# A change to a kernel

A Trainium2 kernel in raw Bass. Each change is traced through the code before it is run; then its result is given, and at the end why.

## The inputs

From the reference program:

~~~python
D_MODEL = 1024
BATCH = 1
SEQ = 2048
DEPTH = 1
DEC_BATCH = 1
DEC_SEQ = 64
PAST_LEN = 256
CHUNK = 64
N_META = 16
HEAD_DIM = 64
SWA_HEADS = 8
SWA_KV_HEADS = 2
SWA_GROUP = SWA_HEADS // SWA_KV_HEADS
WINDOW = 128
WINDOW_CHUNKS = WINDOW // CHUNK
DIFF_HEADS = 4
DIFF_V_DIM = 2 * HEAD_DIM
SWA_Q_W = SWA_HEADS * HEAD_DIM
SWA_KV_W = SWA_KV_HEADS * HEAD_DIM
DIFF_QK_W = DIFF_HEADS * 2 * HEAD_DIM
DIFF_V_W = DIFF_HEADS * DIFF_V_DIM
PROJ_W = SWA_Q_W + 2 * SWA_KV_W + 2 * DIFF_QK_W + DIFF_V_W
MIX_W = SWA_Q_W + DIFF_V_W
D_FF = -(-8 * D_MODEL // (3 * 256)) * 256
ROPE_THETA = 10000.0
NORM_EPS = 1e-6
Q_BLOCK = 128
ATTN_SCALE = HEAD_DIM ** -0.5
kernel_name = 'hymba_swa_sink_diff_attn_stream_step'
_drawn_inputs = setup_inputs
def setup_inputs(seed: int = 0) -> dict:
    key = jax.random.key(seed)
    ks = jax.random.split(key, 24)
    nrm = jax.random.normal
    f32 = jnp.float32
    swa_rows = min(WINDOW, PAST_LEN)
    return {
        'x_prompt': nrm(ks[0], (BATCH, SEQ, D_MODEL), f32),
        'x_sample': nrm(ks[1], (DEC_BATCH, DEC_SEQ, D_MODEL), f32),
        'cache_swa_k': nrm(ks[2], (DEPTH, DEC_BATCH, N_META + swa_rows, SWA_KV_HEADS, HEAD_DIM), f32),
        'cache_swa_v': nrm(ks[3], (DEPTH, DEC_BATCH, N_META + swa_rows, SWA_KV_HEADS, HEAD_DIM), f32),
        'cache_diff_k': nrm(ks[4], (DEPTH, DEC_BATCH, N_META + PAST_LEN, DIFF_HEADS, 2, HEAD_DIM), f32),
        'cache_diff_v': nrm(ks[5], (DEPTH, DEC_BATCH, N_META + PAST_LEN, DIFF_HEADS, DIFF_V_DIM), f32),
        'meta_tokens': nrm(ks[6], (N_META, D_MODEL), f32),
        'norm_mix_g': 1.0 + 0.02 * nrm(ks[7], (DEPTH, D_MODEL), f32),
        'w_in': nrm(ks[8], (DEPTH, D_MODEL, PROJ_W), f32) * D_MODEL ** -0.5,
        'attn_sinks': 0.5 * nrm(ks[9], (DEPTH, SWA_HEADS), f32),
        'lambda_q1': 0.1 * nrm(ks[10], (DEPTH, HEAD_DIM), f32),
        'lambda_k1': 0.1 * nrm(ks[11], (DEPTH, HEAD_DIM), f32),
        'lambda_q2': 0.1 * nrm(ks[12], (DEPTH, HEAD_DIM), f32),
        'lambda_k2': 0.1 * nrm(ks[13], (DEPTH, HEAD_DIM), f32),
        'subln_g': 1.0 + 0.02 * nrm(ks[14], (DEPTH, DIFF_V_DIM), f32),
        'w_out': nrm(ks[15], (DEPTH, MIX_W, D_MODEL), f32) * MIX_W ** -0.5,
        'norm_ffn_g': 1.0 + 0.02 * nrm(ks[16], (DEPTH, D_MODEL), f32),
        'w_gate': nrm(ks[17], (DEPTH, D_MODEL, D_FF), f32) * D_MODEL ** -0.5,
        'w_up': nrm(ks[18], (DEPTH, D_MODEL, D_FF), f32) * D_MODEL ** -0.5,
        'w_down': nrm(ks[19], (DEPTH, D_FF, D_MODEL), f32) * D_FF ** -0.5,
        'final_norm_g': 1.0 + 0.02 * nrm(ks[20], (D_MODEL,), f32),
    }
def setup_inputs(seed=0):
    import zlib
    import numpy as np
    out = dict(_drawn_inputs(seed))
    spreads = {}
    factors = {'attn_sinks': 26.12,
     'lambda_q1': 8.0,
     'subln_g': 5.259,
     'norm_ffn_g': 4.312,
     'final_norm_g': 8.667}
    for name, (base, spread) in spreads.items():
        noise = np.random.default_rng([zlib.crc32(name.encode()), seed]).standard_normal(out[name].shape)
        drawn = base * np.exp(spread * noise) if base else spread * noise
        out[name] = __import__('jax').numpy.asarray(drawn.astype(out[name].dtype))
    for name, factor in factors.items():
        out[name] = (out[name] * factor).astype(out[name].dtype)
    return out
~~~

## The kernel

This version passes the check below. Parts that the changes do not touch are left out, as marked.

~~~python
import math
from contextlib import ExitStack
import numpy as np
import concourse.bass as bass
from concourse import mybir
f32 = mybir.dt.float32
f16 = mybir.dt.float16
bf16 = mybir.dt.bfloat16
i32 = mybir.dt.int32
ACT = mybir.ActivationFunctionType
ALU = mybir.AluOpType
AX = mybir.AxisListType
RMAX = bass.bass_isa.ReduceOp.max
P = 128
D = 1024
KC = D // P
SEQ = 2048
META = 16
DEC = 64
# ... lines 20 to 23 left out
GRP = HS // KVS
HDIF = 4
HC = 2 * HDIF
VD = 2 * HD
# ... lines 28 to 31 left out
PROJ = 2304
NT = SEQ // P
TS = NT
NTT = NT + 1
# ... lines 36 to 40 left out
NKT = NT + 4
VW = VD + 1
# ... lines 43 to 45 left out
        self.nc, self.dram, self.ctx, self.sems = nc, dram, ctx, []
    def sb(self, name, shape, dt, ctx=None):
        return (ctx or self.ctx).enter_context(self.nc.sbuf_tensor(name, shape, dt))
# ... lines 49 to 51 left out
        self.sems.append(self.nc.alloc_semaphore(name=name))
# ... lines 53 to 64 left out
def pow2(nc, link, out, field, tmp_f, tmp_i, src_f, mult, add, lo=1.0, hi=254.0):
# ... lines 66 to 76 left out
 S_O, S_OA, S_OD, S_F7, S_NAI, S_EG) = range(34)
# ... lines 78 to 96 left out
        self.bank, self.before = {}, {}
# ... lines 98 to 113 left out
def phase_project(g, KV, WHL, K1, VH, VL):
    nc, dram = g.nc, g.dram
    with ExitStack() as ctx:
# ... lines 117 to 143 left out
        W32 = KV[:, 0:2 * KC * PROJ].bitcast(f32).rearrange("p (k n) -> p k n", k=KC)
# ... lines 145 to 166 left out
        at = (3 + NKT + 8) * HC * P + HC * (HD + 2)
# ... lines 168 to 173 left out
        SP = [g.ps(f"ws_ps{n}", [P, 512], f32, ctx) for n in range(2)]
# ... lines 175 to 177 left out
        col = lambda c: SC[:, c:c + 1]
# ... lines 179 to 192 left out
        s_ok, e_ok, pl_ok, av_ok, d_step, f_step, o_out = (
# ... lines 194 to 198 left out
        w_in = [s(f"w_chunk_in{k}") for k in range(KC)]
# ... lines 200 to 209 left out
        rows = lambda j: slice(tile_at(j) * P, (tile_at(j) + 1) * P)
        z_stores = lambda j: 16 * (0 if j < 0 else 8 + 2 * j + (2 if j == NT else 0))
        INIT = 17
        with nc.Block() as block:
# ... lines 214 to 369 left out
            def _(pool):
# ... lines 371 to 374 left out
                def rstd(j):
                    pool.wait_ge(stat_ok, j + 1)
                    nc.gpsimd.tensor_tensor(ST[:, 1:2], ST[:, 0:1], ST[:, 5:6], ALU.add).then_inc(pool_step, 1)
                    pool.wait_ge(pool_step, 2 * j + 1)
                    nc.gpsimd.tensor_tensor(ST[:, 2:3], ST[:, 1:2], ST[:, 4:5], ALU.pow).then_inc(pool_step, 1)
                    pool.wait_ge(pool_step, 2 * j + 2)
                    pool.wait_ge(lo_ok, j)
                    nc.gpsimd.tensor_tensor(ST[:, 3:4], ST[:, 2:3], ST[:, 6:7], ALU.mult).then_inc(rs_ok, 1)
# ... lines 383 to 704 left out
            def _(act):
# ... lines 706 to 811 left out
                def exps(j, u):
                    S = SP[u % 2][:, :].rearrange("p (h n) -> p h n", h=GRP)
# ... lines 814 to 1076 left out
                keep_busy(64)
LAG = 3
# ... lines 1079 to 1084 stand in the diff
META_LO = slice(META_ROWS - META, META_ROWS)
class Unit:
    def __init__(self, k, g, c, kind, blocks, rows, parts, cols, buf):
        self.k, self.g, self.c, self.kind, self.blocks, self.rows, self.parts, self.cols, self.buf = (
# ... lines 1089 to 1091 left out
        self.index, self.stage, self.n, self.h = index, stage, n, h
# ... lines 1093 to 1136 left out
        self.units, self.first, self.last = [], [], {}
# ... lines 1138 to 1177 left out
        self.at = [[] for _ in range(self.K)]
# ... lines 1179 to 1222 left out
        return self.first.index(k) if k in self.first[1:-1] else None
def phase_differential(g, WHL, K1, VH, VL):
    nc, dram = g.nc, g.dram
    plan = DiffPlan()
    units, groups, K = plan.units, plan.groups, plan.K
    with ExitStack() as ctx:
# ... lines 1229 to 1250 left out
        SP = [g.ps(f"ds_ps{n}", [P, 512], f32, ctx) for n in range(2)]
        OP = [g.ps(f"do_ps{c}", [P, 2, 512], f32, ctx) for c in range(2)]
        SC = g.SC
        col = lambda c: SC[:, c:c + 1]
# ... lines 1255 to 1265 left out
        n_stages = len(plan.stage_first) - 1
# ... lines 1267 to 1271 left out
        with nc.Block() as block:
            @block.sync
            def _(sp):
                def load_q1(stage):
                    gr = groups[4 * stage]
                    for q in range(gr.nq):
                        r = (gr.tile0 + q) * P
                        sp.dma_start(Q1[stage % 2][:, :, q * P:(q + 1) * P],
                                     g.q1[r:r + P, :].rearrange("p (h n) -> p h n", n=P)).then_inc(q_in[stage % 2], 16)
                def load_ql(stage):
                    gr = groups[4 * stage]
                    for q in range(gr.nq):
                        r = (gr.tile0 + q) * P
                        sp.dma_start(QL[stage % 2][:, q, :, 0:HD], g.ql[r:r + P, :].rearrange("p (h d) -> p h d", d=HD))\
                            .then_inc(ql_in[stage % 2], 16)
# ... lines 1287 to 1299 left out
                for stage in range(n_stages):
                    for h in range(HDIF):
                        if h == HDIF - 1 and stage + 2 < n_stages:
                            sp.wait_ge(s_ok, plan.stage_first[stage + 1])
                            load_q1(stage + 2)
                            sp.wait_ge(t2_ok, 4 * stage + 4)
                            if stage == 0:
# ... lines 1307 to 1312 stand in the diff
            @block.gpsimd
            def _(pool):
# ... lines 1315 to 1486 left out
            def _(pe):
# ... lines 1488 to 1508 left out
                def scores(u):
# ... lines 1510 to 1514 left out
                    if u.k in plan.stage_first:
                        stage = plan.stage_first.index(u.k)
# ... lines 1517 to 1532 left out
                def values(u):
# ... lines 1534 to 1537 left out
                    first = u.k == plan.first[gr.index] or u.k - 1 == plan.last[gr.index, 0]
# ... lines 1539 to 1583 left out
PAIRS = FF // (2 * P)
NORM_BEHIND = 2
ORDER = (0, 4, 1, 5, 2, 6, 3, 7, 16, 8, 12, 9, 13, 10, 14, 11, 15)
Q0 = 9
HALF = (4 * P, 4 * P + DEC // 2)
NC7 = 7 * KC // 2
A_HALF1 = 4 * P + DEC
STEPS = 14
(F_G, F_GI, F_ACT, F_CU, F_D, F_YI) = range(6)
# ... lines 1593 to 1598 left out
D_PAIRS = PAIRS - 1
# ... lines 1600 to 1602 left out
(X1, X2, X3, X4) = range(4)
def down_slots():
    def phase(first, second):
        for tp in (0, 2):
# ... lines 1607 to 1612 left out
SLOTS = down_slots()
# ... lines 1614 to 1621 left out
def norm_unit(q):
    if q < 8:
        return q // 2, q % 2
    return (4, 0) if q == 8 else (5 + (q - Q0) // 2, (q - Q0) % 2)
def turn_at(q, n):
    k = 2 * q + n - 5 if q < Q0 else 2 * (q - Q0) + n + 15
    if k < 0 or k == 15:
        return None
    return k // 4, k % 4
def turn_column(u):
# ... lines 1632 to 1644 stand in the diff
        SH, SL = (at16(48128, D), at16(29696, D)), (at16(49152, D), at16(30720, D))
        mt = lambda at: [at16(at + 1024 * n, KC * P).rearrange("p (k n) -> p k n", k=KC) for n in range(2)]
        MT = ((mt(50176), mt(52224)), (mt(31744), mt(33792)))
        NF = (at32(23552, D), at32(25600, D))
# ... lines 1649 to 1667 left out
        def temp(n, k, w):
            if n < PAIRS:
                return at32(42240 + 1024 * k, w)
            if (n - PAIRS) % 2 == 0:
                return at32(29696 + 576 * k, w)
            return at32((46080 + 576 * k) if k < 9 else (36032 + 576 * (k - 9)), w)
        SI = lambda n, w: temp(n, 0, w)
        P1 = lambda n, x, w: temp(n, 1 + x, w)
# ... lines 1676 to 1686 stand in the diff
        FE = g.sb("pair_fields", [P, 12], f32, ctx)
        FI = g.sb("pair_fields_int", [P, 6], i32, ctx)
        BK = [g.ps(f"bank{n}", [P, 512], f32, ctx) for n in range(8)]
        TM = [BK[4 + n][:, :].bitcast(f16) for n in range(2)]
# ... lines 1691 to 1693 left out
        col = lambda c: SC[:, c:c + 1]
        ps = lambda i, c: PS[:, i, c:c + 1]
        s = lambda n: g.sem("o_" + n)
        m_in, wo_hi, wo_lo, gb_in, wo_st, wo_back, rows_moved = (
            s(n) for n in ("mix_in", "w_out_hi", "w_out_lo", "gain_in", "w_out_stored", "w_out_back", "rows_moved"))
        x_in = [s(f"x_in{n}") for n in range(9)]
        w_in = [s(f"w_out_in{k}") for k in range(KC)]
# ... lines 1701 to 1708 left out
        (gu_max, gu_all, gu_sc, d_max, d_all, d_sc, ws_ok, gw_hi, gw_lo, d_hi, d_lo, y_ok, h_ok, step) = (
            s(n) for n in ("gu_max", "gu_max_all", "gu_scales", "down_max", "down_max_all", "down_scales", "weight_sums",
# ... lines 1711 to 1719 stand in the diff
        g_in, sq_ok, step_p, rs_ok, n_ok = (s(n) for n in ("gain_in", "squares", "pool_step", "rstd", "y_final"))
        stored = [s(f"stored{n}") for n in range(9)]
# ... lines 1722 to 1730 left out
        y_base = lambda e, i: 16 * i if e == 0 else 16 * PAIRS + 30 * i
# ... lines 1732 to 1746 left out
        def basis_region(tp, x):
            return hrow(8 + tp + (4 if x in (X3, X4) else 0))[:, half[1 if x in (X2, X4) else 0]]
        with nc.Block() as block:
            @block.sync
            def _(sp):
# ... lines 1752 to 1757 left out
                    sp.dma_start(M[og(q)], g.mix[t * P:(t + 1) * P, :]).then_inc(m_in, 16)
                def load_rows(q):
# ... lines 1760 to 1765 stand in the diff
                        sp.wait_ge(ws_ok, 4 * i - 1 + c)
                        sp.wait_ge(gw_lo, 7 * (i - 1) + (1, 6)[c])
# ... lines 1768 to 1775 left out
                def store_slot(i, j):
                    sp.wait_ge(gw_lo, 7 * i + j + 1)
                    sp.dma_start(g.gw[i, j], at16(SLOT_AT[j], 2048)).then_inc(gw_st[j], 16)
# ... lines 1779 to 1782 left out
                def slot_back(i, j):
# ... lines 1784 to 1790 left out
                    sp.dma_start(at16(SLOT_AT[j], 2048), g.gw[i, j]).then_inc(gw_back[j], 16)
                def down_back(i):
# ... lines 1793 to 1796 left out
                    else:
                        sp.wait_ge(y_ok, y_base(1, i - 1) + AFTER_B)
                    for h, V in enumerate((DH1, DL1)):
                        sp.dma_start(V, g.wd[i, h].rearrange("p (f n) -> p f n", f=2)).then_inc(d_back, 16)
                def quarter(i, n):
                    if n < 3:
                        sp.wait_ge(tl_ok, 4 * i)
# ... lines 1804 to 1806 left out
                    else:
                        sp.wait_ge(tl_ok, 4 * i + 1)
# ... lines 1809 to 1815 left out
                    else:
                        sp.dma_start(dram["y_sample"], hrow(t)[0:DEC, :]).then_inc(stored[hs(t)], 16)
# ... lines 1818 to 1824 stand in the diff
                        sp.dma_start(GB, g.gain_row.broadcast_to([P, D])).then_inc(gb_in, 16)
# ... lines 1826 to 1828 left out
                sp.wait_ge(wo_lo, KC)
# ... lines 1830 to 1841 left out
                sp.dma_start(GN, dram["final_norm_g"].broadcast_to([P, D])).then_inc(g_in, 16)
# ... lines 1843 to 1888 left out
                for i in range(1, PAIRS):
                    more, sums = i + 1 < PAIRS, i < D_PAIRS
# ... lines 1891 to 1904 left out
            def _(pool):
# ... lines 1906 to 1908 left out
                def rstd(q):
                    pool.wait_ge(sqo_ok, q + 1)
                    nc.gpsimd.tensor_tensor(ST[:, 1:2], ST[:, 0:1], ST[:, 5:6], ALU.add).then_inc(step_o, 1)
                    pool.wait_ge(step_o, 2 * q + 1)
                    nc.gpsimd.tensor_tensor(ST[:, 2:3], ST[:, 1:2], ST[:, 4:5], ALU.pow).then_inc(step_o, 1)
                    pool.wait_ge(step_o, 2 * q + 2)
                    pool.wait_ge(nf_ok, q)
                    nc.gpsimd.tensor_tensor(ST[:, 3:4], ST[:, 2:3], ST[:, 6:7], ALU.mult).then_inc(rso_ok, 1)
# ... lines 1917 to 1932 left out
                def max_gate_up(i):
                    pool.wait_ge(gu_max, i + 1)
                    nc.gpsimd.partition_all_reduce(ME[:, 0:2], ML[:, 0:2], P, RMAX).then_inc(gu_all, 1)
# ... lines 1936 to 1938 left out
                def weight_sums(i):
                    if i == 0:
                        pool.wait_ge(yo_ok, 2 * Q0)
                        pool.wait_ge(wo_st, 32)
# ... lines 1943 to 1948 stand in the diff
                    nc.gpsimd.tensor_tensor(XS[1], XS[3], quad(0, 0), ALU.subtract).then_inc(ws_ok, 1)
                    pool.wait_ge(ws_ok, 4 * i + 3)
                    nc.gpsimd.tensor_tensor(XS[2], quad(0, 1), XS[1], ALU.subtract).then_inc(ws_ok, 1)
                def down_sums(i, b):
                    if b:
                        pool.wait_ge(q_in[3], 16 * (i + 1))
                        pool.wait_ge(tw_ok, 4 * i + 3)
                        nc.gpsimd.tensor_tensor(TX, TZ, TX, ALU.subtract).then_inc(tw_ok, 1)
# ... lines 1957 to 1959 left out
                    nc.gpsimd.tensor_tensor(TY, TX, TY, ALU.subtract).then_inc(tw_ok, 1)
                    pool.wait_ge(tw_ok, 4 * i + 1)
# ... lines 1962 to 1967 stand in the diff
                    left, right, how = ((a21, a22, ALU.add), (a11, a21, ALU.subtract), (sums[0], a11, ALU.subtract),
                                        (sums[2], a12, ALU.subtract))[k]
                    if k == 0:
                        pool.wait_ge(mul_ok, 4 * n + 4)
                    if k > 1:
                        pool.wait_ge(s_ok, 4 * (n - PAIRS) + (None, None, 1, 3)[k])
                    nc.gpsimd.tensor_tensor(sums[k], left, right, how).then_inc(s_ok, 1)
                def row_factor(n):
                    pool.wait_ge(sq_ok, n + 1)
# ... lines 1977 to 1989 stand in the diff
                        max_gate_up(i + 1)
                    max_down(i)
                    if i < 2:
                        max_gate_up(i + 1)
# ... lines 1994 to 2003 left out
                for n in range(PAIRS, PAIRS + 2 * D_PAIRS):
                    i, b = (n - PAIRS) // 2, (n - PAIRS) % 2
# ... lines 2006 to 2011 stand in the diff
            def _(dve):
                link = Chain(dve, step)
                fe = lambda c: FE[:, c:c + 1]
                def mix_lo(q):
                    dve.wait_ge(mh_ok, q + 1)
                    if q:
                        dve.wait_ge(tm_ok, q)
                    m, hi, lo = M[og(q)], SH[og(q)], SL[og(q)]
                    nc.vector.scalar_tensor_tensor(lo[:, half[0]], m[:, half[0]], col(S_A), hi[:, half[0]], ALU.mult, ALU.subtract)
                    nc.vector.scalar_tensor_tensor(lo[:, half[1]], m[:, half[1]], DSC, hi[:, half[1]],
                                                   ALU.mult, ALU.subtract).then_inc(ml_ok, 1)
# ... lines 2023 to 2027 left out
                def residual(q, n):
# ... lines 2029 to 2033 left out
                    nc.vector.scalar_tensor_tensor(out, YO[n][0][:, :], col(S_OA), out, ALU.mult, ALU.add).then_inc(a_ok, 1)
                    dve.wait_ge(a_ok, 2 * q + n + 1)
                    nc.vector.scalar_tensor_tensor(out, YO[n][1][:, :], col(S_OD), out, ALU.mult, ALU.add).then_inc(ho_ok, 1)
                def norm_row(q):
                    u, m = norm_unit(q)
                    dve.wait_ge(rso_ok, q + 1)
                    if q == 8:
                        dve.wait_ge(d_lo, 2 * PAIRS)
                    if u:
                        dve.wait_ge(xh_ok, 4 * u - 2)
                        dve.wait_ge(t_ok, 4 * u)
                    if q == 0:
                        dve.wait_ge(gb_ok, 1)
                    nc.vector.scalar_tensor_tensor(NF[m], hrow(ORDER[q]), ST[:, 3:4], GB, ALU.mult, ALU.mult).then_inc(nf_ok, 1)
                def row_lo(u, m):
                    dve.wait_ge(xh_ok, 4 * u + m + 1)
                    e = 0 if u < 4 else 1
                    c, x = (slice(0, 1024), NF[0]) if m == 0 else (slice(1024, 1536), NF[1][:, half[1]])
                    if m > 1:
                        c, x = slice(1024 * m - 512, 1024 * m + 512), TC[e][:, 1024 * m - 2048:1024 * m - 1024]
                        dve.wait_ge(t_ok, 4 * u + 2 * m - 2)
                    if m == 1 and u == 4:
                        dve.wait_ge(rows_moved, 16)
                    if u:
                        dve.wait_ge(tn_ok, 4 * (u - 1) + m + 1)
                    nc.vector.tensor_tensor(NHL[e][1][:, c], x, NHL[e][0][:, c], ALU.subtract).then_inc(xl_ok, 1)
                def turned_lo(u, b):
                    dve.wait_ge(tn_ok, 4 * u + b + 1)
                    e = 0 if u < 4 else 1
                    c, w = turn_column(u)
                    k = slice(8 * b, min(8 * b + 8, NC7))
                    v = TN[1].rearrange("p (k n) -> p k n", k=KC)
                    nc.vector.tensor_copy(NV[e][1][:, k, c:c + w], v[:, 0:k.stop - k.start, 0:w]).then_inc(n_lo, 1)
                def max_gate_up(i, c):
                    dve.wait_ge(gu_in[c], 32 * (i + 1))
                    if c == 0 and i:
                        dve.wait_ge(gu_sc, i)
                    last = nc.vector.tensor_reduce(ML[:, c:c + 1], F[:, c, :, :, :].rearrange("p w k n -> p w (k n)"), AX.XY, ALU.max,
                                                   apply_absolute_value=True)
                    if c == 1:
                        last.then_inc(gu_max, 1)
# ... lines 2075 to 2093 left out
                def gate_up_scales(i):
                    dve.wait_ge(gu_all, i + 1)
# ... lines 2096 to 2103 stand in the diff
                    link(nc.vector.tensor_copy(FI[:, 0:4], FE[:, 0:4]))
                    nc.vector.tensor_scalar(PS[:, i, 0:4].bitcast(i32), FI[:, 0:4], 23, None, ALU.arith_shift_left).then_inc(gu_sc, 1)
                def down_scales(i):
# ... lines 2107 to 2114 left out
                    nc.vector.tensor_scalar(PS[:, i, 4:6].bitcast(i32), FI[:, 4:6], 23, None, ALU.arith_shift_left).then_inc(d_sc, 1)
                def slot_lo(i, j):
                    dve.wait_ge(gw_hi, 7 * i + j + 1)
                    nc.vector.scalar_tensor_tensor(slot(j, 1), S_OPS[j], ps(i, F_G), slot(j, 0), ALU.mult, ALU.subtract).then_inc(gw_lo, 1)
# ... lines 2119 to 2160 left out
                def sample_act_lo(i, n):
# ... lines 2162 to 2174 left out
                def change_basis(tp, x):
                    v, w = basis_region(tp, x), basis_region(tp, X4)
                    nc.vector.tensor_tensor(v, w, v, ALU.subtract).then_inc(cv_ok, 1)
                def add(e, i, y):
                    t = tiles(e)[y // 2]
                    rows = P if t < NT else DEC
                    dve.wait_ge(y_ok, y_base(e, i) + y + 1)
                    out = hrow(t)[0:rows, half[y % 2]]
                    nc.vector.scalar_tensor_tensor(out, BK[y_bank(e, y)][0:rows, :], PS[0:rows, i, F_YI:F_YI + 1], out,
                                                   ALU.mult, ALU.add).then_inc(h_ok, 1)
                def add_slot(i, n):
                    dve.wait_ge(y_ok, y_base(1, i) + n + 1)
                    if n or i:
                        dve.wait_ge(h_ok, y_base(1, i) + n - 1)
                    if SLOTS[n] is None:
                        rows, out = DEC, hrow(TS)[0:DEC, half[n - SAMPLE]]
                    else:
                        rows, out = P, basis_region(SLOTS[n][2], SLOTS[n][4])
                    nc.vector.scalar_tensor_tensor(out, BK[6 + n % 2][0:rows, :], PS[0:rows, i, F_YI:F_YI + 1], out,
                                                   ALU.mult, ALU.add).then_inc(h_ok, 1)
# ... lines 2195 to 2199 left out
                def out_weight_lo(k):
                    dve.wait_ge(wo_hi, k + 1)
                    nc.vector.scalar_tensor_tensor(WOL[0][:, k, :], W32[:, k, :], out_weight(k), WO[0][:, k, :],
# ... lines 2203 to 2226 stand in the diff
                    if both is not None:
                        row_lo(both, 3)
                mix_lo(0)
# ... lines 2230 to 2234 left out
                for q in range(Q0):
                    output_tile(q)
                    if q in (4, 5):
# ... lines 2238 to 2245 stand in the diff
                    if i == 0:
                        turned_lo(3, 1)
                        turned_lo(3, 2)
                        slot_lo(0, 2)
# ... lines 2250 to 2290 left out
                    if i == 1:
                        slot_lo(2, 0)
                    sum_3(0, i, 512, 1)
# ... lines 2294 to 2301 stand in the diff
                    if i == 0:
                        down_lo(0, 0)
# ... lines 2304 to 2310 left out
                    block_12(0, i, 512, 0)
                    act_lo(0, i, 0, i, 512, 2)
# ... lines 2313 to 2329 stand in the diff
                            max_gate_up(i + 2, max_at[y])
                        if not more and y == 11:
# ... lines 2332 to 2340 left out
                for i in range(PAIRS):
                    for b, (_, w) in enumerate(blocks(1)):
# ... lines 2343 to 2346 left out
                        def adds(*gs):
                            for s_ in gs if i else ():
                                if i == 1 and b == 0 and s_ == 0:
                                    dve.wait_ge(cv_ok, 8)
# ... lines 2351 to 2414 left out
                        if tail:
                            turned_lo(8, 3)
# ... lines 2417 to 2426 stand in the diff
                for n in range(NTT - NORM_BEHIND, NTT):
                    scale_row_tile(n)
            @block.scalar
            def _(act):
                def mix_hi(q):
                    act.wait_ge(m_in, 16 * (q + 1))
                    if q:
                        act.wait_ge(tm_ok, q)
                    if q == Q0:
                        act.wait_ge(gw_lo, 7 * PAIRS)
                    m, hi = M[og(q)], SH[og(q)]
                    nc.scalar.activation(hi[:, half[0]], m[:, half[0]], ACT.Copy, scale=col(S_A))
                    nc.scalar.activation(hi[:, half[1]], m[:, half[1]], ACT.Copy, scale=DSC).then_inc(mh_ok, 1)
# ... lines 2440 to 2450 left out
                def row_hi(u, m):
                    e = 0 if u < 4 else 1
                    if m < 2:
                        act.wait_ge(nf_ok, (2 * u if u < 5 else 2 * u - 1) + (0 if u == 4 else m) + 1)
                    else:
                        act.wait_ge(t_ok, 4 * u + 2 * m - 2)
                    if u == 4 and m == 0:
                        act.wait_ge(y_ok, 16 * PAIRS)
                    if u == 4 and m == 1:
                        act.wait_ge(rows_moved, 16)
                    if u:
                        act.wait_ge(tn_ok, 4 * (u - 1) + m + 1)
                    c, x = ((slice(0, 1024), NF[0]), (slice(1024, 1536), NF[1][:, half[1]]),
                            (slice(1536, 2560), TC[e][:, 0:1024]), (slice(2560, 3584), TC[e][:, 1024:2048]))[m]
                    nc.scalar.activation(NHL[e][0][:, c], x, ACT.Copy).then_inc(xh_ok, 1)
                def turned_hi(u, b):
                    act.wait_ge(tn_ok, 4 * u + b + 1)
                    if u == 0 and b == 0:
                        act.wait_ge(wo_lo, KC)
                    e = 0 if u < 4 else 1
                    c, w = turn_column(u)
                    k = slice(8 * b, min(8 * b + 8, NC7))
                    v = TN[0].rearrange("p (k n) -> p k n", k=KC)
                    nc.scalar.activation(NV[e][0][:, k, c:c + w], v[:, 0:k.stop - k.start, 0:w], ACT.Copy).then_inc(n_hi, 1)
                def slot_hi(i, j):
                    if j == 0:
                        act.wait_ge(gu_sc, i + 1)
                        for w in range(2):
                            act.wait_ge(gu_in[w], 32 * (i + 1))
                    if j > 1:
                        act.wait_ge(ws_ok, 4 * i + (None, None, 3, 1, 2, 4, 4)[j])
                    if i:
                        act.wait_ge(gu_ok, STEPS * (i - 1) + 2 * j + 2)
                        act.wait_ge(gw_st[j], 16 * i)
                    elif j > 1:
                        act.wait_ge(tn_ok, 16)
                    nc.scalar.activation(slot(j, 0), S_OPS[j], ACT.Copy, scale=ps(i, F_G)).then_inc(gw_hi, 1)
# ... lines 2488 to 2512 left out
                def silu(e, i, n, w, m):
# ... lines 2514 to 2521 left out
                    nc.scalar.activation(out, x, ACT.Silu, scale=ps(i, F_GI)).then_inc(si_ok, 1)
                def act_hi(e, i, b, n, w, m):
                    act.wait_ge(mul_ok, 4 * n + m + 1)
                    if e and i > 1 and b == 0 and m == 0:
                        act.wait_ge(y_ok, y_base(1, i - 1))
# ... lines 2527 to 2531 left out
                def sample_act_hi(i, n):
                    act.wait_ge(mul_ok, 4 * n + 4)
                    (a, z, hi, _), = a_parts(1, i, 1, 1, 0)
                    nc.scalar.activation(hi, U2(n, 0, 288)[:, a:z], ACT.Copy).then_inc(sah_ok, 1)
                def act_sum_hi(i, b, n, k):
                    act.wait_ge(s_ok, 4 * (n - PAIRS) + k + 1)
                    nc.scalar.activation(A1(i, 0, S_ORDER[k], 256 * b, 256), SUM(n, k, 256), ACT.Copy).then_inc(sh_ok, 1)
                def row_squares(n):
                    e = 0 if n < 8 else 1
                    act.wait_ge(h_ok, y_base(e, PAIRS - 1) + 2 * (n - 8 * e) + 2)
                    if n == 0:
                        act.wait_ge(gu_ok, STEPS * PAIRS)
                    else:
# ... lines 2545 to 2570 stand in the diff
                    if both is not None:
                        row_hi(both, 3)
                mix_hi(0)
                out_weight_hi(0)
                out_weight_hi(1)
                mixT_hi_out(0)
                for k in range(2, KC):
# ... lines 2578 to 2586 stand in the diff
                    copy_1(0, i, 512, 0)
                    copy_1(0, i, 512, 1)
# ... lines 2589 to 2598 stand in the diff
                            slot_hi(0, j)
                    steady = more and i > 1
                    if steady:
                        slot_hi(i + 1, 0)
# ... lines 2603 to 2687 left out
            def _(pe):
# ... lines 2689 to 2750 left out
                def gate_up(e, i, b, n, j, x):
# ... lines 2752 to 2762 left out
                    at, w = blocks(e)[b]
                    out = BK[PSUM_OF[j] + 3 * x][:, 0:w]
                    first = j in (0, 2, 3)
# ... lines 2766 to 2801 left out
                def down_slot(i, s_):
# ... lines 2803 to 2828 left out
                    o, w, tp, first, _ = SLOTS[s_]
# ... lines 2830 to 2850 left out
                def output_tile(q):
                    last_q = Q0 - 1 if q < Q0 else NTT - 1
# ... lines 2853 to 2902 left out
                for y in range(18):
                    if y in (0, 8):
                        pe.wait_ge(al_ok, act_count(block_no(1, D_PAIRS, 1), 3 if y else 2))
                    down(1, D_PAIRS, y)
def build(nc, dram):
    g = Prog(nc, dram, ExitStack())
    with g.ctx:
# ... lines 2910 to 2918 left out
        g.wo = nc.dram_tensor("w_out_halves_scratch", (2, P, KC * D), f16).ap()
        g.gw = nc.dram_tensor("gate_up_scratch", (PAIRS, 7, P, 2048), f16).ap()
        g.wd = nc.dram_tensor("down_scratch", (PAIRS, 2, P, 2 * D), f16).ap()
# ... lines 2922 to 2930 stand in the diff
            g.q_in, g.ql_in = ([nc.alloc_semaphore(name=f"carry_{m}{n}") for n in range(2)] for m in ("q1_in", "ql_in"))
            g.k2_in = [nc.alloc_semaphore(name=f"carry_k2_in{n}") for n in range(3)]
            g.ao_stored = [nc.alloc_semaphore(name=f"carry_ao_stored{n}") for n in range(KVS)]
            g.kc_in, g.v_in = (nc.alloc_semaphore(name=f"carry_{m}") for m in ("cached_kT_in", "cached_v_in"))
            phase_project(g, KV, WHL, K1, VH, VL)
# ... lines 2936 to 2945 stand in the diff
        ("p_diff_k", (META + SEQ, HC * HD), (1, 1, META + SEQ, HDIF, 2, HD)),
        ("p_diff_v", (META + SEQ, HDIF * VD), (1, 1, META + SEQ, HDIF, VD)),
# ... lines 2948 to 2960 left out
def kernel(**inputs):
# ... lines 2962 to 2964 left out
    rows = [a["x_prompt"][0], a["x_sample"][0], a["meta_tokens"],
# ... lines 2966 to 2975 left out
    dram = {n: nc.dram_tensor(f"in_{n}", v.shape, mybir.dt.from_np(v.dtype), kind="ExternalInput").ap()
            for n, v in arrays.items()}
    for n, shape, _ in _OUT:
        dram[n] = nc.dram_tensor(f"out_{n}", shape, f32, kind="ExternalOutput").ap()
# ... lines 2980 to 2982 left out
~~~

## The check

Each version is built for the chip and then run in the instruction-level simulator with its race detector on. The run must end, and the outputs must be finite and agree with the reference within bounds. A version can fail by a data race, a semaphore race, a deadlock, NaN or inf, wrong values, a read of memory that it has not written, or a refusal by the build. The simulator fills memory that was never written with NaN and refuses most reads of bytes that still belong to an earlier tile.

## Change 1, to the kernel above

~~~diff
--- before.py
+++ after.py
@@ -1079,6 +1079,7 @@
 RING = 5
 NPIECE_SLOTS = 6
 AHEAD = 8
+EARLY = 6
 POOL_FULL = (0, 1, 2)
 META_COPIES = 5
 META_ROWS = META_COPIES * META
@@ -1307,6 +1308,11 @@
                                 for kv in range(KVS):
                                     sp.wait_ge(g.ao_stored[kv], 16 * NTT)
                             load_ql(stage + 2)
+                        if h == HDIF - 1 and stage + 1 == n_stages:
+                            sp.wait_ge(s_ok, plan.first[4 * stage + h])
+                            for k in range(EARLY):
+                                sp.dma_start(g.KV[:, 2 * k * D:2 * (k + 1) * D].bitcast(f32),
+                                             dram["w_out"][0, k * P:(k + 1) * P, :]).then_inc(g.w_early, 16)
                         store(groups[4 * stage + h])
                 for x in range(2):
                     sp.wait_ge(stored[x], 16 * len(groups) // 2)
@@ -1632,13 +1638,13 @@
     if u < 4:
         return u * P, P
     return (4 * P, DEC // 2) if u == 4 else ((u - 5) * P, P)
-def phase_output_ffn(g, U, H, N):
+def phase_output_ffn(g, U, H, N, S):
     nc, dram = g.nc, g.dram
     with ExitStack() as ctx:
         half = slice(0, D // 2), slice(D // 2, D)
-        at16 = lambda at, n: U[:, at:at + n]
-        at32 = lambda at, n: U[:, at:at + 2 * n].bitcast(f32)
-        W32 = N[:, 0:2 * KC * D].bitcast(f32).rearrange("p (k n) -> p k n", k=KC)
+        at16 = lambda at, n: S[:, at:at + n] if at < 4 * D else U[:, at - 4 * D:at - 4 * D + n]
+        at32 = lambda at, n: at16(at, 2 * n).bitcast(f32)
+        W32 = H[:, 0:KC * D].rearrange("p (k n) -> p k n", k=KC)
         wout = lambda at: at16(at, KC * D).rearrange("p (k n) -> p k n", k=KC)
         WO, WOL = (wout(29696), wout(15360)), (wout(37888), wout(4096))
         M = (at32(46080, D), at32(49408, D))
@@ -1676,11 +1682,11 @@
         U2 = lambda n, x, w: temp(n, 3 + x, w)
         U3 = lambda n, x, w: temp(n, 5 + x, w)
         SUM = lambda n, k, w: temp(n, 7 + k, w)
-        NV = [[N[:, h * NC7 * HALF[e]:(h + 1) * NC7 * HALF[e]].rearrange("p (c n) -> p c n", c=NC7) for h in range(2)]
+        NV = [[N[h][:, 0:NC7 * HALF[e]].rearrange("p (c n) -> p c n", c=NC7) for h in range(2)]
               for e in range(2)]
         ST = g.sb("h_stats", [P, 8], f32, ctx)
         FS = g.sb("final_stats", [P, 3, NTT], f32, ctx)
-        PS = g.sb("pair_scales", [P, PAIRS, 6], f32, ctx)
+        PS = S[:, 4 * D:4 * D + 12 * PAIRS].bitcast(f32).rearrange("p (i n) -> p i n", i=PAIRS)
         GX = g.sb("gain_scale", [P, 2], f32, ctx)
         ML = g.sb("pair_max", [P, 4], f32, ctx)
         ME = g.sb("pair_max_all", [P, 4], f32, ctx)
@@ -1711,9 +1717,9 @@
                            "gu_hi", "gu_lo", "down_hi", "down_lo", "y", "h", "dve_step"))
         gu_ok, cp_ok, u2_ok, u3_ok, c22_ok, c21_ok, c12_ok, si_ok, mul_ok, ah_ok, al_ok = (
             s(n) for n in ("products", "p1_copy", "u2", "u3", "c22", "c21", "c12", "silu", "act", "act_hi", "act_lo"))
-        tw_ok, th_ok, tl_ok, s_ok, sh_ok, sl_ok, sah_ok, sal_ok, cv_ok = (
+        tw_ok, th_ok, tl_ok, s_ok, sh_ok, sl_ok, sah_ok, sal_ok, cv_ok, cvp_ok = (
             s(n) for n in ("down_sums", "down_sum_hi", "down_sum_lo", "act_sums", "act_sum_hi", "act_sum_lo", "sample_act_hi",
-                           "sample_act_lo", "basis"))
+                           "sample_act_lo", "basis", "basis_back"))
         q_in = [s(f"down_quarter{n}") for n in range(4)]
         gw_st, gw_back = ([s(f"slot_{m}{n}") for n in range(7)] for m in ("stored", "back"))
         d_st, d_back = s("down_stored"), s("down_back")
@@ -1760,6 +1766,8 @@
                     t = ORDER[q]
                     if q >= Q0:
                         sp.wait_ge(stored[hs(t)], 16)
+                    elif t < KC:
+                        sp.wait_ge(wo_lo, t + 1)
                     sp.dma_start(hrow(t), dram["x"][t * P:(t + 1) * P, :]).then_inc(x_in[hs(t)], 16)
                 def load_gate_up(i, c):
                     if i:
@@ -1818,7 +1826,7 @@
                 for q in range(Q0):
                     load_mix(q)
                     if q == 0:
-                        for k in range(KC):
+                        for k in range(EARLY, KC):
                             sp.dma_start(W32[:, k, :], dram["w_out"][0, k * P:(k + 1) * P, :]).then_inc(w_in[k], 16)
                     load_rows(q)
                     if q == 0:
@@ -1943,6 +1951,8 @@
                     for w in range(2):
                         pool.wait_ge(gu_in[w], 32 * (i + 1))
                     pool.wait_ge(gw_lo, 7 * i)
+                    if i == 1:
+                        pool.wait_ge(gu_sc, 2)
                     nc.gpsimd.tensor_tensor(XS[3], quad(1, 0), quad(1, 1), ALU.add).then_inc(ws_ok, 1)
                     nc.gpsimd.tensor_tensor(XS[0], quad(0, 0), quad(1, 0), ALU.subtract).then_inc(ws_ok, 1)
                     pool.wait_ge(ws_ok, 4 * i + 2)
@@ -1962,6 +1972,9 @@
                     nc.gpsimd.tensor_tensor(TX, TZ, TX, ALU.subtract).then_inc(tw_ok, 1)
                     pool.wait_ge(tw_ok, 4 * i + 2)
                     nc.gpsimd.tensor_tensor(TZ, TZ, TY, ALU.subtract).then_inc(tw_ok, 1)
+                def change_basis_back(tp, x):
+                    v, w = basis_region(tp, x), basis_region(tp, X4)
+                    nc.gpsimd.tensor_tensor(v, w, v, ALU.subtract).then_inc(cvp_ok, 1)
                 def act_sum(n, k):
                     a11, a12, a22, a21 = (v[:, 0:256] for v in (SI(n, 256), P1(n, 0, 256), U3(n, 0, 256), U2(n, 0, 256)))
                     sums = [SUM(n, j, 256) for j in range(4)]
@@ -1977,13 +1990,14 @@
                     nc.gpsimd.tensor_tensor(FS[:, 1, n:n + 1], FS[:, 0, n:n + 1], ST[:, 5:6], ALU.add).then_inc(step_p, 1)
                     pool.wait_ge(step_p, n + 1)
                     nc.gpsimd.tensor_tensor(FS[:, 2, n:n + 1], FS[:, 1, n:n + 1], ST[:, 4:5], ALU.pow).then_inc(rs_ok, 1)
-                for q in range(Q0):
+                for q in range(Q0 - 1):
                     rstd(q)
                     if q % 2:
                         token_sums(q // 2)
                     if q == 6:
                         max_gate_up(0)
                 weight_sums(0)
+                rstd(Q0 - 1)
                 for i in range(PAIRS):
                     more = i + 1 < PAIRS
                     if i > 1 and more:
@@ -2006,6 +2020,11 @@
                     for k in range(4):
                         act_sum(n, k)
                     down_sums(i, b)
+                pool.wait_ge(h_ok, y_base(1, D_PAIRS))
+                for tp in range(1, 4):
+                    change_basis_back(tp, X2)
+                for tp in range(4):
+                    change_basis_back(tp, X3)
                 for n in range(8, NTT):
                     row_factor(n)
             @block.vector
@@ -2096,8 +2115,7 @@
                     top_exponent(fe(6), 0)
                     link(nc.vector.tensor_tensor(fe(6), fe(6), col(S_EG), ALU.add))
                     clamped(fe(F_GI), fe(6), 1.0, -146.0)
-                    link(nc.vector.tensor_tensor(fe(9), col(S_EG), fe(F_GI), ALU.subtract))
-                    link(nc.vector.tensor_scalar(fe(F_G), fe(9), 120.0, None, ALU.add))
+                    link(nc.vector.scalar_tensor_tensor(fe(F_G), col(S_EG), 120.0, fe(F_GI), ALU.add, ALU.subtract))
                     clamped(fe(F_ACT), fe(6), -2.0, 624.0)
                     link(nc.vector.tensor_tensor(fe(7), fe(F_GI), fe(F_ACT), ALU.add))
                     clamped(fe(F_CU), fe(7), 1.0, -127.0)
@@ -2203,24 +2221,33 @@
                                                    ALU.mult, ALU.subtract).then_inc(wo_lo, 1)
                 def output_tile(q):
                     last_q = Q0 - 1 if q < Q0 else NTT - 1
-                    if q < last_q:
+                    if q in (0, Q0):
                         mix_lo(q + 1)
                     if q == Q0:
                         row_lo(4, 0)
                         row_lo(4, 1)
+                    elif q == Q0 - 1:
+                        norm_row(q - 1)
+                        slot_lo(0, 0)
+                        turned_lo(*turn_at(q, 0))
+                        row_lo(*norm_unit(q - 1))
                     elif q:
                         norm_row(q - 1)
                         row_lo(*norm_unit(q - 1))
                     residual(q, 0)
+                    if q == Q0 - 1:
+                        slot_lo(0, 1)
                     if q < last_q:
                         mixT_lo_out(q + 1)
-                    if turn_at(q, 0):
+                    if turn_at(q, 0) and q != Q0 - 1:
                         turned_lo(*turn_at(q, 0))
                     both = 4 if q == Q0 else norm_unit(q - 1)[0] if q and norm_unit(q - 1)[1] else None
                     if both is not None:
                         row_lo(both, 2)
                     if q == Q0 - 1:
                         turned_lo(3, 0)
+                    if q + 2 <= last_q:
+                        mix_lo(q + 2)
                     residual(q, 1)
                     if turn_at(q, 1) and q != Q0 - 1:
                         turned_lo(*turn_at(q, 1))
@@ -2238,8 +2265,6 @@
                         max_gate_up(0, q - 4)
                     if q == 7:
                         gate_up_scales(0)
-                        for j in range(2):
-                            slot_lo(0, j)
                 dve.wait_ge(wo_st, 32)
                 for i in range(PAIRS):
                     more = i + 1 < PAIRS
@@ -2294,8 +2319,6 @@
                     block_22(0, i, 512, 1)
                     if steady:
                         slot_lo(i + 1, 3)
-                    if i == 0:
-                        max_gate_up(1, 1)
                     product_act(0, i, i, 512, 1)
                     block_21(0, i, 512, 0)
                     act_lo(0, i, 0, i, 512, 1)
@@ -2313,17 +2336,19 @@
                     if i and more:
                         slot_lo(i + 1, 5 if steady else 2)
                     if i == 0:
-                        gate_up_scales(1)
+                        max_gate_up(1, 1)
                     block_12(0, i, 512, 1)
                     product_act(0, i, i, 512, 3)
                     act_lo(0, i, 0, i, 512, 3)
                     if not more:
                         norm_row(Q0 - 1)
                         mix_lo(Q0)
-                    slots_at = {1: 0, 3: 1, 6: 2, 9: 3, 12: 4} if i == 0 else {1: 3, 3: 4, 5: 5, 7: 6} if i == 1 else {1: 6}
+                    slots_at = {4: 0, 6: 1, 8: 2, 10: 3, 12: 4} if i == 0 else {1: 3, 3: 4, 5: 5, 7: 6} if i == 1 else {1: 6}
                     max_at = {10: 0, 13: 1} if i else {}
                     for y in range(16):
                         add(0, i, y)
+                        if i == 0 and y == 1:
+                            gate_up_scales(1)
                         if more and y in slots_at:
                             slot_lo(i + 1, slots_at[y])
                         if i + 2 < PAIRS and y in max_at:
@@ -2417,10 +2442,11 @@
                 act_lo(1, D_PAIRS, 1, block_no(1, D_PAIRS, 1), 288, 3)
                 dve.wait_ge(h_ok, y_base(1, D_PAIRS))
                 for y in range(18):
-                    if y < 16 and y % 2 == 0:
-                        change_basis(y // 2 % 4, X2 if y < 8 else X3)
-                    if y < 16:
-                        dve.wait_ge(cv_ok, 8 + y // 2 + 1)
+                    if y == 0:
+                        change_basis(0, X2)
+                        dve.wait_ge(cv_ok, 9)
+                    elif y < 16 and y % 2 == 0:
+                        dve.wait_ge(cvp_ok, y // 2)
                     add(1, D_PAIRS, y)
                     if y % 2 and y // 2 >= NORM_BEHIND:
                         scale_row_tile(8 + y // 2 - NORM_BEHIND)
@@ -2545,26 +2571,36 @@
                         act.wait_ge(sq_ok, n)
                     nc.scalar.activation(SQJ[1], hrow(n), ACT.Square, scale=D ** -0.5, accum_out=FS[:, 0, n:n + 1]).then_inc(sq_ok, 1)
                 def out_weight_hi(k):
-                    act.wait_ge(w_in[k], 16)
+                    if k < EARLY:
+                        act.wait_ge(g.w_early, 16 * EARLY)
+                    else:
+                        act.wait_ge(w_in[k], 16)
                     nc.scalar.activation(WO[0][:, k, :], W32[:, k, :], ACT.Copy, scale=out_weight(k)).then_inc(wo_hi, 1)
                 def output_tile(q):
                     last_q = Q0 - 1 if q < Q0 else NTT - 1
-                    if q < last_q:
+                    if q in (0, Q0):
                         mix_hi(q + 1)
                     if q == Q0:
                         row_hi(4, 0)
                         row_hi(4, 1)
+                    elif q == Q0 - 1:
+                        slot_hi(0, 0)
+                        row_hi(*norm_unit(q - 1))
+                        turned_hi(*turn_at(q, 0))
+                        slot_hi(0, 1)
                     elif q:
                         row_hi(*norm_unit(q - 1))
                     if q < last_q:
                         mixT_hi_out(q + 1)
-                    if turn_at(q, 0):
+                    if turn_at(q, 0) and q != Q0 - 1:
                         turned_hi(*turn_at(q, 0))
                     both = 4 if q == Q0 else norm_unit(q - 1)[0] if q and norm_unit(q - 1)[1] else None
                     if both is not None:
                         row_hi(both, 2)
                     if q == Q0 - 1:
                         turned_hi(3, 0)
+                    if q + 2 <= last_q:
+                        mix_hi(q + 2)
                     squares_out(q)
                     if turn_at(q, 1) and q != Q0 - 1:
                         turned_hi(*turn_at(q, 1))
@@ -2578,9 +2614,6 @@
                     out_weight_hi(k)
                 for q in range(Q0):
                     output_tile(q)
-                    if q == 7:
-                        for j in range(2):
-                            slot_hi(0, j)
                 act.wait_ge(wo_st, 32)
                 for i in range(PAIRS):
                     more = i + 1 < PAIRS
@@ -2589,10 +2622,11 @@
                     if i == 0:
                         turned_hi(3, 1)
                         turned_hi(3, 2)
+                    if i == 0:
+                        slot_hi(0, 2)
                     silu(0, i, i, 512, 0)
                     if i == 0:
                         turned_hi(3, 3)
-                        slot_hi(0, 2)
                     act_hi(0, i, 0, i, 512, 0)
                     if i == 0:
                         for j in range(3, 7):
@@ -2922,9 +2956,10 @@
         g.GF, g.SO = g.sb("gain_ffn", [P, KC], f32), g.sb("gain_sub_scaled", [P, 1], f32)
         g.SG, g.MO = g.sb("gain_sub", [P, 1], f32), g.sb("w_out_max", [P, 8 * KC], f32)
         g.MA, g.ME = (g.sb(f"w_out_{n}", [P, 2], f32) for n in ("max_parts", "max_everywhere"))
+        nk, nv = HC * NTT * P, NKT * HDIF * VW
+        KV = g.sb("keys_values", [P, nk + 2 * nv], f16)
         with ExitStack() as att:
-            nk, nv = HC * NTT * P, NKT * HDIF * VW
-            KV = g.sb("keys_values", [P, nk + 2 * nv], f16, att)
+            g.KV, g.w_early = KV, nc.alloc_semaphore(name="carry_w_out_early")
             K1 = KV[:, 0:nk].rearrange("p (h n) -> p h n", h=HC)
             VH, VL = KV[:, nk:nk + nv], KV[:, nk + nv:nk + 2 * nv]
             WHL = g.sb("w_in_hi_lo", [P, 2 * KC * PROJ], f16, att)
@@ -2936,10 +2971,12 @@
             g.phase_end()
             g.sems += g.q_in + g.ql_in + g.k2_in + g.ao_stored + [g.kc_in, g.v_in]
             phase_differential(g, WHL, K1, VH, VL)
-        H = g.sb("residual_rows", [P, 9 * D], f32)
-        N = g.sb("ffn_inT_sums", [P, 2 * NC7 * HALF[1]], f16)
-        U = g.sb("tail_buffers", [P, 56576], f16)
-        phase_output_ffn(g, U, H, N)
+        rows, sums = 18 * D, NC7 * HALF[1]
+        H = KV[:, 0:rows].bitcast(f32)
+        N = (KV[:, rows:rows + sums], g.sb("ffn_inT_sums_lo", [P, sums], f16))
+        S = KV[:, rows + sums:]
+        U = g.sb("tail_buffers", [P, 56576 - 4 * D], f16)
+        phase_output_ffn(g, U, H, N, S)
 _OUT = [("y_prompt", (SEQ, D), (1, SEQ, D)), ("y_sample", (DEC, D), (1, DEC, D)),
         ("p_swa_k", (META + WIN, KVS * HD), (1, 1, META + WIN, KVS, HD)),
         ("p_swa_v", (META + WIN, KVS * HD), (1, 1, META + WIN, KVS, HD)),
~~~

### Trace

1. The hunks in order.
- `EARLY = 6`.
- Differential phase, sync queue: six DMAs of `w_out` rows into `g.KV`, each adding 16 to `g.w_early`.
- `phase_output_ffn`: new argument `S`; `at16` splits between `S` and `U` at `4 * D`; `W32` moves from `N` to `H`; `NV` takes a pair `N[h]`; `PS` moves into `S`; new semaphore `cvp_ok`.
- `load_rows` waits `wo_lo`; the phase loads only chunks 6 and 7.
- Pool: `weight_sums(1)` waits `gu_sc`; new `change_basis_back`; `rstd(8)` moves behind `weight_sums(0)`; seven basis changes move to Pool.
- Vector: fused `F_G`; `output_tile` reordered (`mix_lo(q + 2)`, `slot_lo(0, 0..1)` at q = 8); `max_gate_up(1, 1)` and `gate_up_scales(1)` later; `cvp_ok` waits.
- Scalar: `out_weight_hi` waits `w_early`; the mirror reordering; `slot_hi(0, 2)` ahead of `silu`.
- `build`: `KV` outlives `att`; `H`, `N[0]`, `S` alias it.

2. Layout of `KV`. NT = 16, NTT = 17, NKT = 20, VW = 129. nk = 8·17·128 = 17408; nv = 20·4·129 = 10320; total 38048 f16. rows = 18432; sums = 28·544 = 15232; `S` starts at 33664 and has 4384 elements. `at16` uses up to 4096 of them; `PS` takes 4096 to 4096 + 12·11 = 4228, inside 4384, at byte 2·37760, a multiple of 4; 66 f32 make 11×6. `wout(4096)` maps to `U[:, 0:8192]`. A region starting below 4096 and crossing it would break; `SLOT_AT` and lines 1649 to 1667 are left out. The last phase's byte total is about unchanged: H, N, U were 36864 + 60928 + 113152 = 210944; now 76096 + 30464 + 104960 = 211520, less the 264 of `PS`.

3. Early load against the keys. Chunks 0 to 5 write f16 elements 0 to 12288 of `KV`. `K1` has 17·128 = 2176 elements per head component, so components 0 to 4 and part of 5 (ends at 13056) are overwritten; components 6 and 7, head 3, stay. Does the load wait for their last readers? `sp.wait_ge(s_ok, plan.first[4 * stage + h])` with h = 3 of the last stage waits for the scores of all units before the last group, in the same form as `sp.wait_ge(s_ok, plan.stage_first[stage + 1])`. The Trainium skill, TensorE page, states that matmuls complete in program order, so the count covers heads 0 to 2. The body of `scores` is left out. `VH` begins at 17408, untouched.

4. Reading the early chunks. `W32[:, k, :]` is f32 columns 1024k.., which is f16 elements 2048k.., the same bytes as the DMA target. `act.wait_ge(g.w_early, 16 * EARLY)` asks for 96, the full total of six DMAs; the Trainium skill, DMA page, says only the full count proves landing, and 96 is that count. The vector read follows `wo_hi`. The printed lines show no `g.phase_end()` after `phase_differential` and `w_early` is not added to `g.sems`, so no clear touches it.

5. `x` rows over `W32`. `load_rows` waits `wo_lo >= t + 1` for t < 8. ORDER[0..8] = 0, 4, 1, 5, 2, 6, 3, 7, 16. Tile t lands on chunk t if `hrow` maps t to slot t; 16 goes to the ninth slot. `wo_lo` follows `wo_hi`, so both readers are done. On the sync queue chunks 6 and 7 are issued before `load_rows(0)`, so `wo_lo` up to 8 is reachable. `out_weight_lo` precedes the q loop at lines 2230 to 2234, left out.

6. Vector and scalar at q = 8. turn_at(8, 0): k = 11, (2, 3). norm_unit(7) = (3, 1). Scalar: `slot_hi(0, 0)` needs `gu_sc >= 1`, given after vector tile 7; then `row_hi(3, 1)` needs `nf_ok >= 8`, from `norm_row(7)`, first in vector tile 8. Vector `slot_lo(0, 0)` needs `gw_hi >= 1`, met. `turned_lo(2, 3)` needs `tn_ok >= 12`, from rows of unit 2, finished at q = 6. `row_lo(3, 1)` waits the same 12. `slot_lo(0, 1)` needs scalar `slot_hi(0, 1)`, behind `turned_hi(2, 3)`, also 12. No cycle among these.

7. Earlier `mix` prefetch. Calls: mix(0), then q = 0 gives mix(1) and mix(2), q = 6 gives mix(8); q = 9 gives mix(10) and mix(11), q = 14 gives mix(16). Each index once, in order. `mix_lo(q + 2)` waits `tm_ok >= q + 2`, the transposes of tile q + 1, which `mixT_lo_out(q + 1)` earlier in the same tile already depends on. `mix_hi(q + 2)` waits `m_in >= 16(q + 3)`; `load_mix(q + 2)` sits behind `load_rows(q + 1)`, which waits only for `wo_lo`. In the second half the rows wait `stored[...]`; the sync order there is left out.

8. Pool order. `weight_sums(0)` waits `yo_ok >= 18`, the PE products of tile 8, and `wo_st >= 32`. It now precedes `rstd(8)`. `rso_ok >= 9` is needed by `norm_row(8)` in the `if not more` branch, in the last pair. `token_sums(3)` ran at q = 7 and stays ahead. Does a writer of `ST[:, 0:1]` overtake the late `rstd(8)`? `squares_out(9)` comes in the second half; its waits are left out. `rstd(8)` waits `sqo_ok >= 9`, from `squares_out(8)`, which precedes scalar's `slot_hi(0, 2)` that needs `ws_ok >= 3`; both are supplied.

9. `gate_up_scales(1)` at y = 1 of pair 0. It needs `gu_all >= 2`. Pool for i = 0 runs `max_down(0)` then `max_gate_up(1)`, waiting `gu_max >= 2`, given by the moved `max_gate_up(1, 1)` before the adds. `weight_sums(1)` then waits `gu_sc >= 2`, reached after `add(0, 0, 1)`. `slot_lo(1, 0)` at y = 4 needs `gw_hi >= 8`; scalar `slot_hi(1, 0)` waits `gu_sc >= 2`, so the scales precede it. `slot_lo(1, 2)` at y = 8 needs `ws_ok >= 7`, reachable after y = 1. The scalar position of `slot_hi(1, ·)` relative to what `y_ok` 1 and 2 need is left out.

10. Fused scale: (S_EG + 120) − F_GI equals the old value; both tensor inputs are `[P, 1]` f32 in SBUF from partition 0, and `link` still chains it.

11. Basis change on Pool. The wait `h_ok >= y_base(1, 10)` = 176 + 300 = 476 covers all slot adds. Pool increments 1 to 3 are X2 of tp 1..3, 4 to 7 are X3 of tp 0..3. Vector at y = 2, 4, 6 waits 1, 2, 3; at y = 8 waits 4, which is (0, X3); y = 14 waits 7. This matches the old `y // 2 % 4`. Hazards: add(y = 1) writes tile 8 half 1, which is X2 of tp 0, changed by vector with `cv_ok >= 9`. The read operand X4 is tile 12 + tp, half 1, written by add at y = 9 + 2tp; (tp, X3) is the last Pool reader and is waited for at y = 8 + 2tp. `cvp_ok` has one producer. Each Pool instruction works within its own partitions, all operands SBUF f32.

12. No fault follows from the printed lines. The riskiest new access is the early DMA over `K1`, closed by `sp.wait_ge(s_ok, plan.first[4 * stage + h])`, next the `x` rows over `W32`, closed by `sp.wait_ge(wo_lo, t + 1)`. Remaining exposure lies in left-out code: `S` aliasing, space, and an ordering cycle. The forecast is a pass.

Verdict before the run: it passes the check (chance of passing: 66 in 100).

### Result

The version passed the check.

## Why change 1 passed

A near version read memory that it had not written, or went out of bounds:

~~~text
RuntimeError: Attempt to read data for sbuf tensor residual_rows (id: 121) accessed memory that's potentially conflicting with
  - keys_values (line 48, 
~~~

From that version to this one (the hunks that bear on the fault; one other is left out):

~~~diff
--- before.py
+++ after.py
@@ -1639,10 +1639,10 @@
         return u * P, P
     return (4 * P, DEC // 2) if u == 4 else ((u - 5) * P, P)
-def phase_output_ffn(g, U, H, N):
+def phase_output_ffn(g, U, H, N, S):
     nc, dram = g.nc, g.dram
     with ExitStack() as ctx:
         half = slice(0, D // 2), slice(D // 2, D)
-        at16 = lambda at, n: U[:, at:at + n]
-        at32 = lambda at, n: U[:, at:at + 2 * n].bitcast(f32)
+        at16 = lambda at, n: S[:, at:at + n] if at < 4 * D else U[:, at - 4 * D:at - 4 * D + n]
+        at32 = lambda at, n: at16(at, 2 * n).bitcast(f32)
         W32 = H[:, 0:KC * D].rearrange("p (k n) -> p k n", k=KC)
         wout = lambda at: at16(at, KC * D).rearrange("p (k n) -> p k n", k=KC)
@@ -2957,7 +2957,7 @@
         g.SG, g.MO = g.sb("gain_sub", [P, 1], f32), g.sb("w_out_max", [P, 8 * KC], f32)
         g.MA, g.ME = (g.sb(f"w_out_{n}", [P, 2], f32) for n in ("max_parts", "max_everywhere"))
+        nk, nv = HC * NTT * P, NKT * HDIF * VW
+        KV = g.sb("keys_values", [P, nk + 2 * nv], f16)
         with ExitStack() as att:
-            nk, nv = HC * NTT * P, NKT * HDIF * VW
-            KV = g.sb("keys_values", [P, nk + 2 * nv], f16, att)
             g.KV, g.w_early = KV, nc.alloc_semaphore(name="carry_w_out_early")
             K1 = KV[:, 0:nk].rearrange("p (h n) -> p h n", h=HC)
@@ -2972,8 +2972,10 @@
             g.sems += g.q_in + g.ql_in + g.k2_in + g.ao_stored + [g.kc_in, g.v_in]
             phase_differential(g, WHL, K1, VH, VL)
-        H = g.sb("residual_rows", [P, 9 * D], f32)
-        N = g.sb("ffn_inT_sums", [P, 2 * NC7 * HALF[1]], f16)
-        U = g.sb("tail_buffers", [P, 56576], f16)
-        phase_output_ffn(g, U, H, N)
+        rows, sums = 18 * D, NC7 * HALF[1]
+        H = KV[:, 0:rows].bitcast(f32)
+        N = (KV[:, rows:rows + sums], g.sb("ffn_inT_sums_lo", [P, sums], f16))
+        S = KV[:, rows + sums:]
+        U = g.sb("tail_buffers", [P, 56576 - 4 * D], f16)
+        phase_output_ffn(g, U, H, N, S)
 _OUT = [("y_prompt", (SEQ, D), (1, SEQ, D)), ("y_sample", (DEC, D), (1, DEC, D)),
         ("p_swa_k", (META + WIN, KVS * HD), (1, 1, META + WIN, KVS, HD)),
~~~

The fragile place is the hand-over of the early `w_out` chunks between phases. The sync queue writes them as `g.KV[:, 2 * k * D:2 * (k + 1) * D]`, and `out_weight_hi` reads them as `W32[:, k, :]`, a view of `H`.

The rule comes from the check's description and the message: the simulator refuses most reads of bytes that still belong to an earlier tile. In the near version `keys_values` was allocated under `att`, and `H` was a new tensor, `g.sb("residual_rows", [P, 9 * D], f32)`. The printed part of the message names these two tensors. The refused read is likely `out_weight_hi(0)`; the message names no instruction. There the right data depended on the allocator placing `residual_rows` at the address of `keys_values`; what a chip would have returned was not run.

Here `KV = g.sb("keys_values", [P, nk + 2 * nv], f16)` stands outside `att`, and `H = KV[:, 0:rows].bitcast(f32)` keeps writer and reader on one tensor: f32 column 1024k is f16 element 2048k. The kernel before the change needed neither line, since `W32` lay in `N` and all eight chunks were loaded there within the phase. Ordering comes from `act.wait_ge(g.w_early, 16 * EARLY)`, 96, the full count that the Trainium skill's page "DMA: Bandwidth & Descriptors" requires.

The trace in hindsight. The forecast was right. Step 4 decided it: `W32` and the DMA target are the same bytes of `KV`, behind the wait for 96. Step 1 noted that `KV` outlives `att`, but step 12 did not rank that as the main risk.

Step 6 is false in one detail: `row_lo(3, 1)` does not wait for 12, since `dve.wait_ge(tn_ok, 4 * (u - 1) + m + 1)` gives 10 for u = 3 and m = 1. It stands behind `turned_lo(2, 3)`, which does wait for 12, so the step's conclusion is unaffected. Step 2 sums to 210944 and 211520 but never compares with the limit; 2816 for `FF` is inferred. Steps 3, 5, 7, 8 and 9 rested on left-out lines: `scores`, `hrow`, the sync order, `squares_out`, the place of `slot_hi(1, 0)`. Step 4 argued from an unprinted `phase_end`. The pass settles space, the `at16` split, the late `rstd(8)` and the ordering cycle for the build and simulator; the chip was not run.

To carry over. When a load is issued one phase early into a buffer of the earlier phase, check that the later reader is a view of that same tensor and that the allocation outlives the phase's scope, then check the waits on both sides of the load.
